# A change to a kernel

A Trainium2 kernel in raw Bass. Each change is traced through the code before it is run; then its result is given, and at the end why.

## The inputs

From the reference program:

~~~python
D_MODEL = 1024
BATCH = 1
SEQ = 512
DEPTH = 2
DEC_BATCH = 1
DEC_SEQ = 64
PAST_LEN = 128
CHUNK = 64
N_PAR_LAYERS = (DEPTH + 1) // 2
N_GM_LAYERS = DEPTH // 2
POOL_WINDOWS = (2, 4, 8, 16)
POOL_GROUPS = 4
POOL_GROUP_DIM = D_MODEL // 8
POOL_WIDTH = POOL_GROUPS * POOL_GROUP_DIM
POOL_STATE = max(POOL_WINDOWS) - 1
N_HEADS = 8
HEAD_DIM = D_MODEL // 16
N_KV_HEADS = 4
Q_PER_KV = N_HEADS // N_KV_HEADS
ATT_WIDTH = N_HEADS * HEAD_DIM
N_IDX_HEADS = 8
IDX_DIM = 64
TOPK_MAX = 256
Q_BLOCK = 128
ROPE_THETA = 500000.0
MIX_WIDTH = POOL_WIDTH + ATT_WIDTH
GM_CHUNK = 128
GM_HALF = D_MODEL
GM_GROUPS = 8
GM_GROUP_DIM = GM_HALF // GM_GROUPS
N_EXPERT_GROUPS = 4
EXPERTS_PER_GROUP = 8
N_EXPERTS = N_EXPERT_GROUPS * EXPERTS_PER_GROUP
TOPK_IN_GROUP = 2
D_EXPERT = D_MODEL // 4
MOE_BLOCK = 128
RMS_EPS = 1e-6
LN_EPS = 1e-5
kernel_name = "hybrid_pool_dsa_gmlp_hmoe_stream_step"
~~~

The reference program's inputs, by name, type and shape:

~~~text
x_prompt: float32 [1, 512, 1024]
x_sample: float32 [1, 64, 1024]
cache_k: float32 [1, 1, 128, 4, 64]
cache_v: float32 [1, 1, 128, 4, 64]
cache_idx_k: float32 [1, 1, 128, 64]
state_pool: float32 [1, 1, 15, 512]
norm_mix: float32 [2, 1024]
norm_ffn: float32 [2, 1024]
norm_final: float32 [1024]
par_w_in: float32 [1, 1024, 2120]
par_pool_w: float32 [1, 4, 128, 128]
par_pool_scale: float32 [1, 512]
par_w_out: float32 [1, 1024, 1024]
gm_w_in: float32 [1, 1024, 2048]
gm_ln_g: float32 [1, 1024]
gm_ln_b: float32 [1, 1024]
gm_ws: float32 [1, 8, 128, 128]
gm_bs: float32 [1, 8, 128]
gm_w_out: float32 [1, 1024, 1024]
moe_router_group: float32 [2, 1024, 4]
moe_router_expert: float32 [2, 1024, 32]
moe_w_gate: float32 [2, 32, 1024, 256]
moe_w_up: float32 [2, 32, 1024, 256]
moe_w_down: float32 [2, 32, 256, 1024]
~~~

## The kernel

This version passes the check below. Parts that the changes do not touch are left out, as marked.

~~~python
from contextlib import ExitStack
import numpy as np
import concourse.bass as bass
from concourse import mybir
F32 = mybir.dt.float32
F32R = mybir.dt.float32r
BF16 = mybir.dt.bfloat16
I32 = mybir.dt.int32
U32 = mybir.dt.uint32
ALU = mybir.AluOpType
ACT = mybir.ActivationFunctionType
AX = mybir.AxisListType
P = 128
D = 1024
C = D // P
TP, TS = 512, 64
T = TP + TS
PAST = 128
ROWS = [P] * (TP // P) + [TS]
T0 = [P * j for j in range(len(ROWS))]
NT = len(ROWS)
PW_ = 512
NG = 4
HIST = 15
# ... lines 25 to 27 left out
QC = QKV // 4
OQ, OK_, OV, OQI, OKI, OWI = 0, 512, 768, 1024, 1536, 1600
NE, EG, NGRP = 32, 8, 4
FE = 256
BLK = 64
PAIRS = NE * BLK // P
MAIN = NE * BLK
NOV = 18
NPB = PAIRS + NOV // 2 + 1
OOB = 1 << 15
# ... lines 38 to 42 left out
LINE = HIST + TP + HIST + TS
XP0, XS0 = HIST, HIST + TP + HIST
HALF = T // 2
SCALE = HD ** -0.5
CON = {}
# ... lines 48 to 54 stand in the diff
def constants():
    con = np.zeros((P, NCON), np.float32)
    def put(name, a):
        lo, hi = CON[name]
        con[:, lo:hi] = a
    put("ident", np.eye(P))
    half = 8
    inv = (np.float32(1.0) / (np.float32(500000.0) ** (np.arange(half, dtype=np.float32) / np.float32(half)))).astype(np.float32)
    pos = np.stack([np.arange(P) + P * j for j in range(4)] + [PAST + np.arange(P)], 1).astype(np.float32)
    ang = (pos[:, :, None] * inv[None, None, :]).astype(np.float32)
    put("cos", np.cos(ang).reshape(P, -1))
    put("sin", np.sin(ang).reshape(P, -1))
    r = np.arange(P)
    put("tri", (r[:, None] <= r[None, :]))
    put("upper", (r[:, None] < r[None, :]))
    put("ones", 1.0)
    e = np.arange(NE)
    put("iota", r)
# ... lines 73 to 83 stand in the diff
    es = ExitStack()
    with es:
        sb = lambda name, shape, dt=F32: es.enter_context(nc.sbuf_tensor(name, shape, dt))
        sem = lambda name: es.enter_context(nc.semaphore(name))
        ps = [es.enter_context(nc.psum_tensor(f"bank{i}", [P, 512], F32)) for i in range(8)]
        dram = lambda name, shape, dt=F32: nc.dram_tensor(name, shape, dt, kind="Internal").ap()
        h_rows = [dram(f"h_rows{l}", [T, D]) for l in range(2)]
        y_rows = [dram(f"y_rows{l}", [2 * T, D]) for l in range(2)]
        x = sb("x", [P, NT, D])
# ... lines 93 to 97 left out
        mid = sb("mid", [P, 7168])
        dw_at = place()
        dw = sb("dw", [P, 2, C, 512])
        gain = sb("gain", [P, D])
        con = sb("con", [P, NCON])
        wr = sb("wr", [P, C, 4 + NE])
        cbf = sb("cbf", [P, 2, P], BF16)
        pscale = sb("pscale", [P, NG])
        st = sb("st", [P, 64])
        eps = sb("eps", [P, 3])
        cell = sb("cell", [1, 6])
        tab = sb("tab", [P, NPB, 2], I32)
# ... lines 110 to 114 left out
        def c_(name, n=None):
            lo, hi = CON[name]
            v = con[:, lo:hi]
            return v.rearrange("p (a b) -> p a b", a=n) if n else v
# ... lines 119 to 136 left out
        kTs = cut(ring, NKV * (PAST + TS)).rearrange("p (a t) -> p a t", a=NKV)
# ... lines 138 to 144 left out
        ut = mid[:, 0:2 * T].rearrange("p (b n) -> p b n", b=2)
        um = mid[:, 2 * T:3 * T]
# ... lines 147 to 150 left out
        hr = mid[:, 0:2048].rearrange("p (b n) -> p b n", b=2)
        row = lambda n, j: mid[:, j * D:(j + 1) * D] if n == 4 else hr[:, j % 2, :]
        sm = mid[:, 2048:4096].rearrange("p (a n) -> p a n", a=4)
# ... lines 154 to 160 stand in the diff
        ta, tb = mid[:, 4728:4728 + LINE], mid[:, 4728 + LINE:4728 + 2 * LINE]
        pool_out = [ta[:, 0:PW_], tb[:, 0:PW_]]
        heads_in = [[R[:, j, lo + P * g:lo + P * (g + 1)] for lo in (OQI, OQ) for g in range(4)] for j in range(NT)]
        rt = mid[:, 6144:6528].rearrange("p (a n) -> p a n", a=4)
        pw = mid[:, 6528:7040].rearrange("p (g n) -> p g n", g=NG)
        sp15 = sb("sp15", [HIST, 512])
        xg = hr
        xT = mid[:, 2048:4096].rearrange("p (b c n) -> p b c n", b=2, c=C)
        yb = mid[:, 4096:6144].rearrange("p (b n) -> p b n", b=2)
        sg, hh = mid[:, 6144:6400], mid[:, 6400:6656]
        hhT = mid[:, 6656:7168].rearrange("p (b c n) -> p b c n", b=2, c=2)
        cb = ring[:, 10240:20480].rearrange("p (j k n) -> p j k n", j=NT, k=2)
        v = mid[:, 2048:7168].rearrange("p (j n) -> p j n", j=NT)
        hTf = ring[:, 0:C * T].rearrange("p (c t) -> p c t", c=C)
        rounded = lambda name, shape, at: nc.alloc_sbuf_tensor_at(name, shape, F32R, offset=at)
        hTl = rounded("hT_low", [P, C, T], ring_at)
# ... lines 177 to 181 left out
        rq = mid[:, 2048:6144]
        rat = [0]
        def rcut(n, k=None):
            w = rq[:, rat[0]:rat[0] + n]
            rat[0] += n
            return w.rearrange("p (j n) -> p j n", j=k) if k else w
        ls = rcut(NT * 36, NT)
        igp = rcut(NT * NGRP, NT)
        mg = rcut(NT, NT)
        igf = rcut(NT, NT)
        lem = rcut(NT * NE, NT)
        me = rcut(NT * 8, NT)
        ie = rcut(NT * 8, NT)
        ief = rcut(NT * 2, NT)
        oh = [rcut(NT * NE, NT) for _ in range(2)]
        mbf = rcut(NT * NE // 2).bitcast(BF16).rearrange("p (j n) -> p j n", j=NT)
        cnt = rcut(NE)
        cnti = rcut(NE).bitcast(I32)
        nov = rcut(NE)
        inc = rcut(NE)
        dlt = rcut(NE)
        slt = rcut(NT * NE, NT)
        slo = [rcut(NT * NE, NT) for _ in range(2)]
        slf = rcut(NT * 2, NT)
        gex = rcut(NT * 4, NT)
        gsm = rcut(NT * 2, NT)
        gdf = rcut(NT * 2, NT)
        ov1 = rcut(NOV * NE, NOV)
# ... lines 210 to 216 stand in the diff
        s_con, s_small, s_xl = sem("con_loaded"), sem("small_loaded"), [sem(f"x_loaded{j}") for j in range(NT)]
        s_cache, s_gain, s_wr = sem("cache_loaded"), sem("gain_loaded"), sem("router_loaded")
        s_dw, s_dwf = [sem(f"dense_loaded{b}") for b in range(2)], sem("dense_used")
# ... lines 220 to 225 stand in the diff
        s_res = sem("residual_added")
        s_pps, s_pev = sem("proj_done"), sem("proj_copied")
        s_dup, s_rope, s_tt, s_te = sem("keys_doubled"), sem("roped"), sem("heads_turned"), sem("heads_copied")
# ... lines 229 to 234 left out
        s_ops = sem("dense_out_done")
        s_lz, s_lg, s_m, s_cnt, s_slot = sem("logits_zeroed"), sem("logits"), sem("choices"), sem("counts"), sem("slots")
# ... lines 237 to 239 left out
        s_tab, s_tabc = sem("slots_inverted"), sem("slot_tab_written")
# ... lines 241 to 276 left out
        logit_bank = (ps[6], ps[4])
# ... lines 278 to 285 left out
        def _(sp):
            def dense(q):
                if q >= 2:
                    sp.wait_ge(s_dwf, q - 1)
                if q == 2:
                    src = a["par_w_in"][0, :, 0:PW_].rearrange("(p c) n -> p c n", c=C)
                elif q < 5:
                    lo = PW_ + order(q)
                    src = a["par_w_in"][0, :, lo:lo + QC].rearrange("(p c) n -> p c n", c=C)
                elif q < 7:
                    src = a["par_w_out"][0, :, (q - 5) * 512:(q - 4) * 512].rearrange("(c p) n -> p c n", c=C)
                elif q < 11:
                    lo = [1024, 1536, 0, 512][q - 7]
                    src = a["gm_w_in"][0, :, lo:lo + 512].rearrange("(p c) n -> p c n", c=C)
                else:
                    src = a["gm_w_out"][0, :, (q - 11) * 512:(q - 10) * 512].rearrange("(c p) n -> p c n", c=C)
                sp.dma_start(dw[:, q % 2, :, 0:src.shape[2]], src).then_inc(s_dw[q % 2], 16)
            def load_gain(n):
                src = [a["norm_mix"][0], a["norm_ffn"][0], a["norm_mix"][1], a["norm_ffn"][1], a["norm_final"]][n]
                if n:
                    sp.wait_ge(s_h, NT * n)
                sp.dma_start(gain[:, :], src.partition_broadcast(P)).then_inc(s_gain, 16)
# ... lines 308 to 315 stand in the diff
                        sp.dma_start(dst[:, k, i], a[w][l, bass.ds(e0 + k, 1)]
                                     .rearrange("e (p c) n -> p (e c) n", c=C)).then_inc(signal, 16)
            def downs(l, e0, dst, signal):
# ... lines 319 to 321 left out
            def store_rows(n, l, tiles=range(NT)):
                for j in tiles:
                    sp.wait_ge(s_h, NT * n + j + 1)
                    sp.dma_start(h_rows[l][T0[j]:T0[j] + ROWS[j], :], row(n, j)[0:ROWS[j], :]).then_inc(s_hst[j % 2], 16)
# ... lines 326 to 376 left out
            sp.dma_start(x[0:TS, 4, :], a["x_sample"][0]).then_inc(s_xl[4], 16)
# ... lines 378 to 398 left out
            for o, lo, w in ((2, OK_, 256), (3, OV, 256), (4, OKI, 64)):
# ... lines 400 to 402 left out
                sp.dma_start(dst, R[0:TS, 4, lo:lo + w]).then_inc(s_kvo, 16)
# ... lines 404 to 431 left out
            sp.dma_start(out[10][0, 0], v[0:TS, 4, :]).then_inc(s_gvo, 16)
# ... lines 433 to 450 left out
            for j in range(NT):
                sp.wait_ge(s_h, 4 * NT + j + 1)
                dst = out[0][0, T0[j]:T0[j] + P, :] if j < 4 else out[1][0]
                sp.dma_start(dst, row(4, j)[0:ROWS[j], :]).then_inc(s_hst[j % 2], 16)
            sp.wait_ge(s_hst[0], 16 * 9)
            sp.wait_ge(s_hst[1], 16 * 6)
# ... lines 457 to 459 left out
        def _(pool):
            done = [0]
            def link(ins):
# ... lines 463 to 469 stand in the diff
            pool.memset(line[:, :, 0:HIST], 0.0).then_inc(s_pz, 1)
            link(pool.memset(index[:, 0, 0:P], 0.0))
            pool.memset(index[0:64, 0, 64:P], FAR).then_inc(s_m0, 1)
# ... lines 473 to 475 left out
            for g in range(NG):
                src, w = line[:, g, :], 1
                for i in range(g + 1):
                    dst = (ta, tb)[i % 2]
                    w *= 2
                    link(pool.tensor_tensor(dst[:, w - 1:LINE], src[:, w - 1:LINE], src[:, w - 1 - w // 2:LINE - w // 2], ALU.add))
                    src = dst
                dst = (ta, tb)[(g + 1) % 2]
                pool.tensor_tensor(dst[:, XP0:XP0 + 16], src[:, XP0:XP0 + 16], c_("rcnt", NG)[:, g, :], ALU.mult)
                link(pool.tensor_scalar(dst[:, XP0 + 16:LINE], src[:, XP0 + 16:LINE], 1.0 / w, None, ALU.mult))
# ... lines 486 to 488 left out
            def carry(signal, to, before):
                pool.wait_ge(signal, before)
                pool.tensor_tensor(cell[:, to:to + 1], cell[:, 4:5], cell[:, 5:6], ALU.add).then_inc(signal, 1)
            def take_index(dst, l, i, n):
                pool.tensor_copy(dst, tab[:, bass.ds(i, 1), :].rearrange("p a v -> p (a v)")).then_inc(s_cry[l], 1)
# ... lines 494 to 512 left out
            def hT_low(j, written, before):
                pool.wait_ge(written, before + j + 1)
                cols = slice(T0[j], T0[j] + ROWS[j])
                pool.tensor_tensor(hTl[:, :, cols], hTf[:, :, cols], hTh[:, :, cols].bitcast(F32), ALU.subtract).then_inc(s_hl, 1)
            for l in range(2):
# ... lines 518 to 524 stand in the diff
                    gather(l, i + 2, b, 2 * i + 2, i + 1)
                    scatter(l, i, b, 2 * i + 3)
                with pool.Fori(0, PAIRS // 2 - 1) as r:
# ... lines 528 to 534 left out
                with pool.If(npairs > 0):
                    pool.tensor_tensor(cell[:, 2 * l + 1:2 * l + 2], cell[:, 4:5], cell[:, 5:6], ALU.add).then_inc(o_cry[l], 1)
                    pool.wait_ge(s_sc[l][0], 16 * PAIRS // 2)
                    pool.nop().then_inc(o_fr[l], 1)
                    with pool.Fori(0, npairs) as m:
                        pool.wait_ge(o_t[l], m + 1)
                        carry(o_cry[l], 2 * l + 1, 7 * m + 1)
                        pool.tensor_copy(gix[:, 0, :], tab[:, bass.ds(m + PAIRS + 1, 1), :].rearrange("p a v -> p (a v)")).then_inc(o_cry[l], 1)
# ... lines 543 to 547 left out
                        pool.tensor_copy(six[:, 0, :], tab[:, bass.ds(m + PAIRS, 1), :].rearrange("p a v -> p (a v)")).then_inc(o_cry[l], 1)
# ... lines 549 to 557 left out
                for b in range(2):
                    pool.wait_ge(s_sc[l][b], 16 * PAIRS // 2)
                pool.wait_ge(o_xg[l], 16)
# ... lines 561 to 567 stand in the diff
        @block.scalar
        def _(act):
            def copy(dst, src, scale=1.0):
                return act.activation(dst, src, ACT.Copy, scale=scale)
            def split(q):
                act.wait_ge(s_dw[q % 2], 16 * (q // 2 + 1))
                if q == 8:
                    act.wait_ge(s_res, 15)
                elif q > 8:
                    act.wait_ge(s_dwf, q - 1)
                for k in range(2):
                    copy(high[q - 7][:, 4 * k:4 * k + 4, :], dw[:, q % 2, 4 * k:4 * k + 4, :]).then_inc(s_hi, 1)
            def turned(j, dsts, low=None, at=None):
                low = 2 * (j % 2) if low is None else low
                at = T0[j] if at is None else at
                for dst in dsts:
                    for k in range(2):
                        ins = copy(dst[:, 4 * k:4 * k + 4, at:at + ROWS[j]],
                                   ps[low + k][:, :].rearrange("p (c t) -> p c t", c=4)[:, :, 0:ROWS[j]])
                return ins
            def square(n, j, before):
                if n == 0:
                    act.wait_ge(s_xl[j], 16)
                else:
                    act.wait_ge(s_res, before)
                act.activation(junk[0:ROWS[j], :], x[0:ROWS[j], j, :], ACT.Square, scale=D ** -0.5,
                               accum_out=st[0:ROWS[j], j:j + 1]).then_inc(s_ssq, 1)
# ... lines 595 to 616 stand in the diff
            norm(0)
            def proj_copy(q, j):
                n = UNIT["proj", q, j]
                acc = unit_bank(n)
                act.wait_ge(s_pps, n + 1)
                if ROWS[j] == P:
                    copy(R[:, j, order(q):order(q) + QC], acc[:, 0:QC]).then_inc(s_pev, 1)
                else:
                    h = QC // 2
                    copy(R[0:TS, j, order(q):order(q) + h], acc[0:TS, 0:h])
                    copy(R[0:TS, j, order(q) + h:order(q) + QC], acc[TS:P, 0:h]).then_inc(s_pev, 1)
            def heads_turned(j):
# ... lines 629 to 631 left out
                copy(qT[:, :, T0[j]:T0[j] + ROWS[j]], b0[:, :, 0:ROWS[j]], -SCALE)
                dst = kT[:, :, T0[j]:T0[j] + P] if j < 4 else kTs[:, :, PAST:PAST + TS]
                copy(dst, b1[:, :, 0:ROWS[j]]).then_inc(s_te, 1)
            for task in tasks:
                if task[0] == "proj":
                    proj_copy(task[1], task[2])
                elif task[0] == "pool":
# ... lines 639 to 642 left out
                    if m % 2 == 0:
                        copy(line[:, g, XP0:XP0 + HALF], acc[:, 0:HALF]).then_inc(s_pev, 1)
                    else:
                        copy(line[:, g, XP0 + HALF:XP0 + TP], acc[:, 0:TP - HALF])
                        copy(line[:, g, XS0:LINE], acc[:, TP - HALF:HALF]).then_inc(s_pev, 1)
                elif task[0] == "state":
# ... lines 649 to 651 left out
                    copy(pool_out[task[1]][0:HIST, :], unit_bank(n)[0:HIST, :]).then_inc(s_pev, 1)
# ... lines 653 to 664 left out
                elif task[0] == "turn":
# ... lines 666 to 672 left out
                    if i == 0:
                        copy(kiTs[:, 0:PAST], b0[:, 0, :])
                        copy(line[:, :, XS0 - HIST:XS0], ps[0][:, 128:192].rearrange("p (g n) -> p g n", g=4)[:, :, 0:HIST])
                        copy(kTs[:, :, 0:PAST], b1).then_inc(s_te, 1)
                    else:
# ... lines 678 to 680 left out
                        copy(dst, b1[:, 0, 0:ROWS[j]]).then_inc(s_te, 1)
# ... lines 682 to 689 left out
            def exp(u):
# ... lines 691 to 693 left out
                act.activation(sm[0:r, u % 4, 0:n], sm[0:r, u % 4, 0:n], ACT.Exp, bias=st[0:r, 20 + u % 4:21 + u % 4],
                               scale=-1.0, accum_out=st[0:r, 10 + u % 4:11 + u % 4]).then_inc(s_ex, 1)
            def probsT(u):
# ... lines 697 to 702 left out
                src, dst = (z.rearrange("p (c n) -> p c n", c=4) for z in (ps[u % 2][:, :], pT[:, u % 2, :]))
                if b < 4:
                    copy(dst[:, 0:b + 1, :], src[:, 0:b + 1, :]).then_inc(s_pte, 1)
                else:
                    copy(dst[:, 0, 0:TS], src[:, 0, 0:TS])
                    copy(dst[0:TS, 1, 0:TS], src[0:TS, 1, 0:TS]).then_inc(s_pte, 1)
            def heads(g):
                b, k = g // NKV, g % NKV
                act.wait_ge(s_pv, 2 * g + 2)
                copy(heads_in[b][4 + k][:, 0:ROWS[b]], ps[4][:, 0:ROWS[b]]).then_inc(s_oe, 1)
            exp(0)
            exp(1)
            for g in range(NP2):
# ... lines 716 to 725 left out
                if g >= 8:
                    j = g // 4 - 2
                    if g % 4 == 0:
                        square(1, j, 2 * j + 2)
                    elif g % 4 == 2:
                        hT_copy(1, j, 0)
# ... lines 732 to 739 stand in the diff
                act.activation(gsm[:, :, 1:2], gdf[:, :, 0:1], ACT.Exp).then_inc(s_ge, 1)
                def turned(i, b, first=False):
                    act.wait_ge(s_xt, i + 1 + PAIRS * l)
                    if not first:
                        act.wait_ge(s_gud, i - 1 + PAIRS * l)
                    for k in range(2):
                        ins = copy(xT[:, b, 4 * k:4 * k + 4, :], ps[k][:, :].rearrange("p (c t) -> p c t", c=4))
                    ins.then_inc(s_xte, 1)
                def rest(i, b, g, first=False, last=False):
# ... lines 749 to 757 left out
                    copy(yb[:, b, 512:1024], ps[7][:, :]).then_inc(s_yea, 1)
# ... lines 759 to 769 left out
                with act.If(npairs > 0):
                    with act.Fori(0, npairs) as m:
# ... lines 772 to 779 left out
                        copy(yb[:, 0, 512:1024], ps[7][:, :]).then_inc(o_y[l], 1)
# ... lines 781 to 793 left out
            def v_roots():
                act.wait_ge(s_va, NT)
                act.activation(st[:, 46:51], st[:, 37:46:2], ACT.Sqrt, bias=eps[:, 1:2]).then_inc(s_vr, 1)
# ... lines 797 to 803 left out
            def gated_high(n):
                act.wait_ge(s_gu, n + 1)
                copy(gTh[:, n, :], ut[:, n % 2, :]).then_inc(s_gth, 1)
# ... lines 807 to 821 left out
        def _(dve):
            done = [0]
            def link(ins):
                done[0] += 1
                ins.then_inc(s_dc, 1)
                dve.wait_ge(s_dc, done[0])
            def inverse_root(r, square, root, e, dst):
                link(dve.reciprocal(dst, root))
                link(dve.scalar_tensor_tensor(st[0:r, 60:61], square, e, dst, ALU.add, ALU.mult))
                link(dve.tensor_scalar(st[0:r, 60:61], st[0:r, 60:61], dst, 3.0, ALU.mult, ALU.subtract))
                link(dve.scalar_tensor_tensor(dst, st[0:r, 60:61], -0.5, dst, ALU.mult, ALU.mult))
            def norm_tile(n, j):
# ... lines 834 to 845 stand in the diff
                for j in range(NT):
                    if j + 1 < NT:
                        first(j + 1)
                    norm_tile(n, j)
            def rope(j, lo, nh, dup, dst_n):
# ... lines 851 to 853 left out
                co = cos[0:r, j, :].unsqueeze(1).to_broadcast([r, nh, 8])
                si = sin[0:r, j, :].unsqueeze(1).to_broadcast([r, nh, 8])
                t = [rt[0:r, k, 0:nh * 8].rearrange("p (h d) -> p h d", h=nh) for k in range(4)]
                dve.tensor_tensor(t[0], x1, co, ALU.mult)
                dve.tensor_tensor(t[1], x2, si, ALU.mult)
                dve.tensor_tensor(t[2], x2, co, ALU.mult)
                link(dve.tensor_tensor(t[3], x1, si, ALU.mult))
                dve.tensor_tensor(x1, t[0], t[1], ALU.subtract)
                link(dve.tensor_tensor(x2, t[2], t[3], ALU.add))
# ... lines 863 to 866 left out
            dve.tensor_copy(cbf[:, 0, :], c_("upper"))
            dve.tensor_copy(cbf[:, 1, :], c_("ones")).then_inc(s_bf, 1)
            norm(0, lambda j: None)
            dve.wait_ge(s_cache, 64)
            dve.tensor_copy(kdc[:, 0, :].rearrange("p (b n) -> p b n", b=2), kic.unsqueeze(1).to_broadcast([P, 2, HD]))
# ... lines 872 to 887 left out
            def index_add(b, lo=0, hi=NIH):
                r, n = ROWS[b], nkeys(b)
                acc = index[0:r, b, 0:n]
                for h in range(lo, hi):
# ... lines 892 to 894 left out
                    if h == 0:
                        dve.tensor_scalar(acc, rl[0:r, u % 8, 0:n], wi, None, ALU.mult).then_inc(s_ia, 1)
                    else:
                        dve.scalar_tensor_tensor(acc, rl[0:r, u % 8, 0:n], wi, acc, ALU.mult, ALU.add).then_inc(s_ia, 1)
                    dve.wait_ge(s_ia, u + 1)
            def top_k(b):
# ... lines 901 to 907 left out
                dve.tensor_scalar(acc, acc, 0.5 * (NEG_SEL + NEG_ADM), FAR, ALU.is_gt, ALU.mult).then_inc(s_mb, 1)
# ... lines 909 to 921 left out
            def masked(u):
# ... lines 923 to 931 left out
                dve.tensor_tensor_reduce(sm[0:r, u % 4, 0:n], ps[2 + u % 2][0:r, 0:n], index[0:r, b, 0:n], 1.0, 3.0e38,
                                         ALU.add, ALU.min, st[0:r, 20 + u % 4:21 + u % 4]).then_inc(s_sm, 1)
            def normed(u):
# ... lines 935 to 938 left out
                dve.tensor_scalar(sm[0:r, u % 4, 0:n], sm[0:r, u % 4, 0:n], st[0:r, 56 + u % 2:57 + u % 2], None,
                                  ALU.mult).then_inc(s_pr, 1)
            def tile_add(n):
                j, hf = n // 2, n % 2
# ... lines 943 to 946 left out
                if r == P:
                    dve.tensor_tensor(xs, xs, acc[0:r, :], ALU.add).then_inc(s_res, 1)
                else:
                    dve.tensor_tensor(xs[:, 0:256], xs[:, 0:256], acc[0:r, 0:256], ALU.add)
                    dve.tensor_tensor(xs[:, 256:512], xs[:, 256:512], acc[r:P, 0:256], ALU.add).then_inc(s_res, 1)
            masked(0)
            masked(1)
            for g in range(NP2):
# ... lines 955 to 961 left out
                elif g == 4:
# ... lines 963 to 965 left out
                elif g % 4 == 2:
                    tile_add(2 * (g // 4 - 1))
                elif g >= 8 and g % 4 == 0:
                    tile_add(2 * (g // 4 - 2) + 1)
                elif g >= 8 and g % 4 == 1:
                    norm_tile(1, g // 4 - 2)
# ... lines 972 to 978 stand in the diff
                dve.memset(ps[4][64:P, 144:180], 0.0).then_inc(s_lz, 1)
                dve.wait_ge(s_gain, 16 * (2 * k + 2))
                for n in range(2 * NT):
                    hf, j = n // NT, n % NT
                    r = ROWS[j]
# ... lines 984 to 995 stand in the diff
                link(dve.tensor_scalar(igp, lg4, 0.0, float(NGRP), ALU.is_lt, ALU.mult))
                link(dve.tensor_tensor(igp, igp, c_("iota")[:, 0:NGRP].unsqueeze(1).to_broadcast([P, NT, NGRP]), ALU.add))
                link(dve.tensor_reduce(igf, igp, AX.X, ALU.min))
                link(dve.tensor_tensor(lem, bc("egrp"), igf.to_broadcast([P, NT, NE]), ALU.not_equal))
                link(dve.scalar_tensor_tensor(lem, lem, NEG, ls[:, :, 4:36], ALU.mult, ALU.add))
# ... lines 1001 to 1008 left out
                for k in range(2):
                    ins = dve.tensor_tensor(oh[k], bc("iota"), ief[:, :, k:k + 1].to_broadcast([P, NT, NE]), ALU.is_equal)
                link(ins)
                dve.tensor_tensor(mbf, oh[0], oh[1], ALU.add).then_inc(s_m, 1)
                dve.wait_ge(s_cnt, l + 1)
                link(dve.tensor_scalar(cnti, ps[5][:, 160:192], float(BLK - 1), None, ALU.add))
                link(dve.tensor_scalar(cnti, cnti, 6, None, ALU.logical_shift_right))
                link(dve.tensor_scalar(nov, cnti, -1.0, 0.0, ALU.add, ALU.max))
                link(dve.tensor_tensor_scan(inc, c_("ones")[:, 0:NE], nov, 0.0, ALU.mult, ALU.add))
                link(dve.tensor_tensor(dlt, inc, nov, ALU.subtract))
                link(dve.tensor_scalar(dlt, dlt, float(BLK), float(MAIN - BLK), ALU.mult, ALU.add))
                link(dve.tensor_tensor(dlt, dlt, c_("base"), ALU.subtract))
                pp = ps[5][:, 0:160].rearrange("p (j n) -> p j n", j=NT)
                link(dve.scalar_tensor_tensor(slt, pp, float(BLK), dlt.unsqueeze(1).to_broadcast([P, NT, NE]), ALU.is_ge, ALU.mult))
                link(dve.tensor_tensor(slt, slt, pp, ALU.add))
                link(dve.tensor_tensor(slt, slt, bc("base"), ALU.add))
                for k in range(2):
                    ins = dve.tensor_tensor(slo[k], slt, oh[k], ALU.mult)
                link(ins)
                for k in range(2):
                    ins = dve.tensor_reduce(slf[:, :, k:k + 1], slo[k], AX.X, ALU.add)
# ... lines 1030 to 1033 left out
                link(dve.tensor_scalar(slhi[:, 0], slhi[:, 0], 7, None, ALU.logical_shift_right))
                link(dve.tensor_copy(slh, slhi))
                dve.tensor_tensor(ohl, c_("iota").unsqueeze(1).to_broadcast([P, 2 * NT, P]),
# ... lines 1037 to 1050 stand in the diff
                link(dve.tensor_copy(ov2[:, NOV:NOV + 1], inc[:, NE - 1:NE]))
                link(dve.tensor_scalar(ov2[:, NOV + 1:NOV + 2], inc[:, NE - 1:NE], 1.0, None, ALU.add))
                link(dve.tensor_copy(ovf[:, :], ov2))
                dve.tensor_scalar(ovf[:, NOV + 1:NOV + 2], ovf[:, NOV + 1:NOV + 2], 1, None, ALU.logical_shift_right).then_inc(s_ovf, 1)
                dve.wait_ge(s_ge, l + 1)
                link(dve.tensor_reduce(gdf[:, :, 0:1], gex, AX.X, ALU.add))
                link(dve.tensor_scalar(gdf[:, :, 1:2], gsm[:, :, 1:2], 1.0, None, ALU.add))
                link(dve.tensor_tensor(gdf[:, :, 0:1], gdf[:, :, 0:1], gdf[:, :, 1:2], ALU.mult))
                link(dve.reciprocal(gates[:, :, 0:1], gdf[:, :, 0:1]))
                dve.tensor_tensor(gates[:, :, 1:2], gates[:, :, 0:1], gsm[:, :, 1:2], ALU.mult).then_inc(s_gat, 1)
                dve.wait_ge(s_gat, l + 1)
            def experts(l):
                def pair(i, b, g, first=False):
# ... lines 1064 to 1066 left out
                    dve.tensor_tensor(hh, sg, ps[2 + b][:, FE:2 * FE], ALU.mult).then_inc(s_hh, 1)
# ... lines 1068 to 1082 left out
                with dve.If(npairs > 0):
                    with dve.Fori(0, npairs) as m:
                        dve.wait_ge(o_sg[l], m + 1)
                        dve.tensor_tensor(hh, sg, ps[2][:, FE:2 * FE], ALU.mult).then_inc(o_h[l], 1)
# ... lines 1087 to 1093 left out
            def combine(l, j):
# ... lines 1095 to 1098 left out
                dve.scalar_tensor_tensor(x[0:r, j, :], cb[0:r, j, 1, :], gates[0:r, j, 1:2], x[0:r, j, :],
                                         ALU.mult, ALU.add).then_inc(s_res, 1)
# ... lines 1101 to 1114 left out
            for j in range(NT):
# ... lines 1116 to 1120 left out
                dve.bn_aggr(st[0:r, 36 + 2 * j:38 + 2 * j], st[0:r, 24:36]).then_inc(s_va, 1)
                dve.wait_ge(s_va, j + 1)
                dve.scalar_tensor_tensor(v[0:r, j, :], v[0:r, j, :], st[0:r, 36 + 2 * j:37 + 2 * j], lng[0:r, :], ALU.subtract, ALU.mult).then_inc(s_vc, 1)
# ... lines 1124 to 1131 left out
            for j in range(NT):
                r = ROWS[j]
                dve.scalar_tensor_tensor(v[0:r, j, :], v[0:r, j, :], st[0:r, 51 + j:52 + j], lnb[0:r, :], ALU.mult, ALU.add).then_inc(s_ln, 1)
            def gate(n):
# ... lines 1136 to 1140 left out
                dve.tensor_tensor(um[:, 0:TP].rearrange("p (j t) -> p j t", j=4), ps[lo][:, :].rearrange("p (j t) -> p j t", j=4),
                                  gbT[:, n, :].unsqueeze(1).to_broadcast([P, 4, P]), ALU.add)
                dve.tensor_tensor(um[:, TP:T], ps[lo + 1][:, 0:TS], gbT[:, n, 0:TS], ALU.add).then_inc(s_mxe, 1)
                dve.wait_ge(s_mxe, n + 1)
                dve.wait_ge(s_gev, 2 * NT + n + 1)
                dve.tensor_tensor(ut[:, n % 2, :], ut[:, n % 2, :], um, ALU.mult).then_inc(s_gu, 1)
# ... lines 1147 to 1155 left out
        def _(pe):
            def turn(dst, src, k):
                return pe.transpose(dst, src, ident[0:k, 0:k])
            def norm_turn(n, j, low=None):
                r = ROWS[j]
                pe.wait_ge(s_h, NT * n + j + 1)
# ... lines 1162 to 1170 stand in the diff
            norm_turn(0, 1)
            def split_product(acc, q, j, hi, lo, ready=None):
                cols = slice(T0[j], T0[j] + ROWS[j])
                for c in range(C):
                    if ready is not None:
                        pe.wait_ge(ready, c + 1)
                    for n, (left, right) in enumerate(((hi, high[q - 7]), (hi, dwl[:, q % 2]), (lo, high[q - 7]))):
                        ins = pe.matmul(acc, left[:, c, cols], right[:, c, :],
                                        start=(c == 0 and n == 0), stop=(c == C - 1 and n == 2))
                return ins
            def plain_steps(bank, q, j, w, left, signal, n):
                r = ROWS[j]
                for c in range(C):
                    for k in range(1 if r == P else 2):
                        acc = bank[:, 0:w] if r == P else bank[64 * k:64 * k + 64, 0:w // 2]
                        cols = dw[:, q % 2, c, 0:w] if r == P else dw[:, q % 2, c, k * w // 2:(k + 1) * w // 2]
                        ins = pe.matmul(acc, left(c), cols, start=(c == 0), stop=(c == C - 1))
# ... lines 1188 to 1193 left out
            def proj_steps(q, j):
# ... lines 1195 to 1197 left out
                if q == 0:
                    pe.wait_ge(s_ht, j + 1)
# ... lines 1200 to 1215 left out
            for task in tasks:
# ... lines 1217 to 1236 left out
                elif task[0] == "state":
                    k, n = task[1], UNIT[task]
                    pe.wait_ge(s_pev, max(n - 3, UNIT["pool", 7] + 1))
                    for g in range(NG):
                        src = line[:, g, XP0 + TP - HIST:XP0 + TP] if k == 0 else line[:, g, LINE - HIST:LINE]
# ... lines 1242 to 1254 left out
                elif task[0] == "turn":
# ... lines 1256 to 1258 left out
                    if i == 0:
                        pe.wait_ge(s_ht, NT)
                        pe.wait_ge(s_dup, 1)
                        turn(ps[0][:, 0:P], kdc[:, 0, :], P)
                        for g in range(NG):
                            turn(ps[0][:, P + 16 * g:P + 16 * g + HIST], sp15[:, g * P:(g + 1) * P], HIST)
                            ins = turn(ps[1][:, g * P:(g + 1) * P], kdc[:, 1 + g, :], P)
                    elif i < 6:
# ... lines 1267 to 1269 left out
                        for k in range(4):
                            turn(ps[0][:, k * P:k * P + r], R[0:r, j, OQI + k * P:OQI + (k + 1) * P], r)
                        ins = turn(ps[1][:, 0:r], kdi[0:r, j % 2, :], r)
# ... lines 1273 to 1275 left out
                else:
# ... lines 1277 to 1282 left out
                    lo = 64 * (h % 2)
                    keys = kiTs if b == 4 else kiT
                    pe.matmul(ps[2 + u % 2][0:ROWS[b], 0:nkeys(b)], qiT[lo:lo + 64, h // 2, T0[b]:T0[b] + ROWS[b]],
# ... lines 1286 to 1300 stand in the diff
                if g:
                    pe.wait_ge(s_sm, 2 * g)
                else:
                    pe.wait_ge(s_ie, 4 * NIH)
                keys = kTs if b == 4 else kT
                for i in range(2):
                    lo = 64 * i
                    pe.matmul(ps[2 + i][0:ROWS[b], 0:nkeys(b)], qT[lo:lo + 64, k, T0[b]:T0[b] + ROWS[b]],
                              keys[lo:lo + 64, k, 0:nkeys(b)], start=True, stop=True).then_inc(s_s, 1)
            def chunks(b):
                if b == 4:
                    return [(P, vc[:, :]), (TS, R[0:TS, 4, OV:OV + 256])]
                return [(P, R[:, c, OV:OV + 256]) for c in range(b + 1)]
            def probs_turn(g):
# ... lines 1315 to 1319 left out
                if g >= 8 and g % 4 == 3:
                    pe.wait_ge(s_ht, NT + g // 4 - 1)
                for u in (2 * g, 2 * g + 1):
                    pe.wait_ge(s_pr, u + 1)
                    for c, (k, _) in enumerate(chunks(b)):
                        ins = turn(ps[u % 2][0:k, c * P:c * P + r], sm[0:r, u % 4, c * P:c * P + k], r)
# ... lines 1326 to 1341 left out
            def out_steps(n):
                j, hf = n // 2, n % 2
# ... lines 1344 to 1347 left out
                if n >= 2:
                    pe.wait_ge(s_res, n - 1)
# ... lines 1350 to 1362 left out
            for g in range(NP2):
# ... lines 1364 to 1372 left out
                if g >= 8 and g % 4 == 2:
                    norm_turn(1, g // 4 - 2, 0)
                elif g >= 8 and g % 4 == 3:
                    logits(0, g // 4 - 2)
            for n in (8, 9):
# ... lines 1378 to 1386 stand in the diff
                    q, r = 5 + 6 * k + hf, ROWS[j]
                    if j == 0:
                        dense_ready(q)
                    if n in (0, 2):
                        pe.wait_ge(s_gev, 2 * NT + C - 1 + n // 2)
                    if n >= 3:
                        pe.wait_ge(s_res, 15 * k + n - 2)
                    split_product(out_bank(n)[0:r, :], q, j, gTh, gTl, None if n else s_gtl).then_inc(s_ops, 1)
                    if j == NT - 1:
                        pe.wait_ge(s_ops, 10 * k + n + 1)
                        pe.nop().then_inc(s_dwf, 1)
                    if n > NT + 1:
# ... lines 1399 to 1407 stand in the diff
                for j in range(NT):
                    for i in range(j + 1):
                        k, r = ROWS[i], ROWS[j]
# ... lines 1411 to 1414 left out
                                    start=(i == 0), stop=(i == NT - 1))
                ins.then_inc(s_cnt, 1)
                pe.wait_ge(s_slot, l + 1)
# ... lines 1418 to 1424 stand in the diff
                def turn_rows(b):
                    for c in range(C):
                        ins = turn(ps[c // 4][:, (c % 4) * P:(c % 4 + 1) * P], xg[:, b, c:D:C], P)
# ... lines 1428 to 1434 left out
                def turn_hidden():
                    for c in range(2):
                        ins = turn(ps[4][:, c * P:(c + 1) * P], hh[:, c:FE:2], P)
                    return ins
                def down(b, w):
                    for c in range(2):
                        for hf in range(2):
                            for k in range(2):
                                ins = pe.matmul(ps[6 + hf][64 * k:64 * k + 64, :], hhT[:, b, c, 64 * k:64 * k + 64],
                                                w[:, k, c, hf * 512:hf * 512 + 512], start=(c == 0), stop=(c == 1))
# ... lines 1445 to 1496 left out
            route(0)
            experts(0)
            norm_turn(2, 0)
# ... lines 1500 to 1506 stand in the diff
            def gm_in(n):
                q, j = 7 + n // NT, n % NT
# ... lines 1509 to 1519 left out
            def u_in(n):
                q, cols = 9 + n // 4, slice(n % 4 * P, (n % 4 + 1) * P)
# ... lines 1522 to 1524 left out
                for c in range(C):
                    for i, (w, rows) in enumerate(((high[q - 7], hTh), (dwl[:, q % 2], hTh), (high[q - 7], hTl))):
                        for k in range(2):
                            ins = pe.matmul(ps[u_bank(n) + k][:, 0:HALF], w[:, c, cols], rows[:, c, k * HALF:(k + 1) * HALF],
# ... lines 1529 to 1576 left out
~~~

## The check

Each version is built for the chip and then run in the instruction-level simulator with its race detector on. The run must end, and the outputs must be finite and agree with the reference within bounds. A version can fail by a data race, a semaphore race, a deadlock, NaN or inf, wrong values, a read of memory that it has not written, or a refusal by the build. The simulator fills memory that was never written with NaN and refuses most reads of bytes that still belong to an earlier tile. The race detector takes semaphore waits and drains, with what follows from them, as order. Queue order serves between TensorE's matmuls and transposes, except in the row-tile case below; on another engine it does not order a compute instruction's write after an earlier compute instruction's read, whatever the distance. It also counts as data races, when nothing orders them, two engines on one PSUM bank and 32-partition quadrant, reads included; two matmuls from different row tiles of one tiling mode into one bank and quadrant; and two Pool instructions in which different Q7 cores both read or both write the same 16 partitions, the cores being counted from each operand's start partition. A wait on an engine's compute instruction covers its earlier compute instructions. Most reads of SBUF or PSUM bytes last written under another tensor's name are refused, padding included.

## Change 1, to the kernel above

~~~diff
--- before.py
+++ after.py
@@ -48,7 +48,7 @@
 _at = 0
 for _name, _w in [("ident", P), ("cos", NT * 8), ("sin", NT * 8), ("tri", P), ("upper", P), ("ones", P),
                   ("iota", P), ("egrp", NE), ("base", NE), ("rcnt", NG * 16),
-                  ("parts", 8 * NT)]:
+                  ("parts", 4 * NT)]:
     CON[_name] = (_at, _at + _w)
     _at += _w
 NCON = _at
@@ -73,11 +73,10 @@
     put("egrp", e // EG)
     put("base", e * BLK)
     put("rcnt", np.concatenate([1.0 / np.minimum(np.arange(16) + 1, 2 << g) for g in range(NG)]))
-    parts = np.zeros((P, 2, NT, 2, 2), np.float32)
+    parts = np.zeros((P, 2, NT, 2), np.float32)
     for j in range(NT):
         for k in range(2):
-            parts[:, 0, j, k, 0], parts[:, 1, j, k, 0] = T0[j] - OOB, r
-            parts[:, 0, j, k, 1], parts[:, 1, j, k, 1] = 2 * T0[j] - OOB, 2 * r + k
+            parts[:, 0, j, k], parts[:, 1, j, k] = 2 * T0[j] - OOB, 2 * r + k
     put("parts", parts.reshape(P, -1))
     return con
 def build(nc, a, out):
@@ -154,7 +153,8 @@
         pT = mid[:, 4096:5120].rearrange("p (a n) -> p a n", a=2)
         kd = mid[:, 5120:6144].rearrange("p (b a n) -> p b a n", b=2, a=4)
         hTn = mid[:, 5120:6144].rearrange("p (c t) -> p c t", c=C)
-        junk = mid[:, 6144:7168]
+        junk = mid[:, 6144:6656].bitcast(BF16)
+        hT4 = mid[:, 6656:7168].rearrange("p (c t) -> p c t", c=C)
         ckr = mid[:, 2048:2304]
         dT = mid[:, 0:4 * T].rearrange("p (g t) -> p g t", g=NG)
         line = mid[:, 2304:2304 + NG * LINE].rearrange("p (g t) -> p g t", g=NG)
@@ -210,7 +210,7 @@
         ov2 = rcut(NOV + 2)
         ohl = rcut(NT * P).bitcast(BF16).rearrange("p (a n) -> p a n", a=2 * NT)
         ohh = rcut(2 * NT * NPB, 2 * NT)
-        sval = rcut(4 * NT * NPB).bitcast(BF16).rearrange("p (h a q v) -> p h a q v", h=2, a=2 * NT, q=NPB)
+        sval = rcut(2 * NT * NPB).bitcast(BF16).rearrange("p (h a q) -> p h a q", h=2, a=2 * NT)
         slh = rcut(2 * 2 * NT).rearrange("p (h a) -> p h a", h=2)
         slhi = rcut(2 * 2 * NT).bitcast(I32).rearrange("p (h a) -> p h a", h=2)
         assert rat[0] <= 4096
@@ -220,6 +220,8 @@
         s_pwl, s_gml = sem("pool_w_loaded"), sem("gmlp_small_loaded")
         s_ssq, s_h, s_tp, s_ht = sem("squares"), sem("rows_normed"), sem("rows_turned"), sem("hT_written")
         s_eps = sem("eps_set")
+        s_gx, s_rt4, s_rc4 = sem("last_rows_by_gain"), sem("last_rows_turned"), sem("last_rows_copied")
+        TURNS = (0, NT, 2 * NT - 1, 3 * NT - 1)
         s_hi, s_lo, s_hl = sem("weights_high"), sem("weights_low"), sem("hT_low_written")
         s_rs, s_va, s_vr, s_vc = sem("rstd"), sem("v_stats"), sem("v_rstd"), sem("v_centred")
         s_hst = [sem(f"rows_stored{b}") for b in range(2)]
@@ -308,8 +310,8 @@
             def load_router(l):
                 if l:
                     sp.wait_ge(s_lg, 1)
-                sp.dma_start(wr[:, :, 0:4], a["moe_router_group"][l].rearrange("(p c) n -> p c n", c=C)).then_inc(s_wr, 16)
-                sp.dma_start(wr[:, :, 4:36], a["moe_router_expert"][l].rearrange("(p c) n -> p c n", c=C)).then_inc(s_wr, 16)
+                sp.dma_start(wr[:, :, 0:4], a["moe_router_group"][l].rearrange("(c p) n -> p c n", c=C)).then_inc(s_wr, 16)
+                sp.dma_start(wr[:, :, 4:36], a["moe_router_expert"][l].rearrange("(c p) n -> p c n", c=C)).then_inc(s_wr, 16)
             def gate_ups(l, e0, dst, signal, ks=(0, 1)):
                 for k in ks:
                     for i, w in enumerate(("moe_w_gate", "moe_w_up")):
@@ -463,7 +465,7 @@
                 done[0] += 1
                 ins.then_inc(s_pc, 1)
                 pool.wait_ge(s_pc, done[0])
-            pool.memset(st[:, 36:46], 1.0).then_inc(s_eps, 1)
+            pool.memset(st[:, 18:46], 1.0).then_inc(s_eps, 1)
             pool.memset(eps[:, 0:1], 1e-6).then_inc(s_eps, 1)
             pool.memset(eps[:, 1:2], 1e-5).then_inc(s_eps, 1)
             link(pool.memset(cell[:, :], 0.0))
@@ -518,7 +520,8 @@
                 pool.wait_ge(s_tabc, l + 1)
                 for b in range(2):
                     pool.wait_ge(s_hst[b], 16 * ((3 - b) * (l + 1)))
-                pool.wait_ge(s_tp, NT * (2 * l + 2))
+                pool.wait_ge(s_tp, (2 * NT - 1) * (l + 1))
+                pool.wait_ge(s_rt4, 2 * (l + 1))
                 gather(l, 0, 0, 0)
                 gather(l, 1, 1, 1)
                 def step(i, b):
@@ -561,7 +564,7 @@
                 pool.nop().then_inc(s_moe[l], 1)
                 if l == 0:
                     for j in range(NT):
-                        hT_low(j, s_ht, 2 * NT)
+                        hT_low(j, s_ht, TURNS[2])
                     pool.wait_ge(s_lo, 2)
                     for q in range(8, 13):
                         weights_low(q)
@@ -595,22 +598,29 @@
                 act.wait_ge(s_ssq, NT * n + j + 1)
                 act.activation(st[0:ROWS[j], 5 + j:6 + j], st[0:ROWS[j], j:j + 1], ACT.Sqrt, bias=eps[0:ROWS[j], 0:1]).then_inc(s_rs, 1)
             def hT_copy(n, j, low=None):
-                act.wait_ge(s_tp, NT * n + j + 1)
+                act.wait_ge(s_tp, TURNS[n] + j + 1)
                 if n in (1, 3):
                     turned(j, (hTn,), low, 0).then_inc(s_ht, 1)
                 else:
                     turned(j, (hTh, hTf) if n == 2 else (hT,), low).then_inc(s_ht, 1)
+            def last_copy(l, hf):
+                act.wait_ge(s_rt4, 2 * l + hf + 1)
+                copy(hT4[:, 4 * hf:4 * hf + 4, :], ps[hf][:, :].rearrange("p (c t) -> p c t", c=4)[:, :, 0:TS]).then_inc(s_rc4, 1)
             def norm(n):
                 before = lambda j: [0, 10, 15, 25, 30][n] - NT + j + 1
                 ahead = n % 2 == 0
                 if ahead:
                     square(n, 0, before(0))
                 for j in range(NT):
+                    if n == 3 and j == NT - 1:
+                        last_copy(1, 0)
                     if not ahead:
                         square(n, j, before(j))
                     elif j + 1 < NT:
                         square(n, j + 1, before(j + 1))
-                    if n < 4:
+                    if n == 3 and j == NT - 1:
+                        last_copy(1, 1)
+                    elif n < 4:
                         hT_copy(n, j)
             act.wait_ge(s_eps, 3)
             act.activation(eps[:, 2:3], eps[:, 0:1], ACT.Sqrt)
@@ -732,8 +742,9 @@
             act.activation(eps[:, 2:3], eps[:, 0:1], ACT.Sqrt)
             square(1, 3, 8)
             hT_copy(1, 3, 2)
+            last_copy(0, 0)
             square(1, 4, 10)
-            hT_copy(1, 4, 0)
+            last_copy(0, 1)
             def experts(l):
                 act.wait_ge(s_nrm4, l + 1)
                 act.activation(gex[:, :, :], ls[:, :, 0:4], ACT.Exp)
@@ -834,12 +845,23 @@
                 r = ROWS[j]
                 dve.wait_ge(s_rs, NT * n + j + 1)
                 inverse_root(r, st[0:r, j:j + 1], st[0:r, 5 + j:6 + j], 1e-6, st[0:r, 14 + j:15 + j])
+                if n in (1, 3) and j == NT - 1:
+                    dve.wait_ge(s_gx, n + 1)
+                    dve.wait_ge(s_rt4, n + 1)
+                    dve.tensor_scalar(row(n, j)[0:r, :], row(n, j)[0:r, :], st[0:r, 14 + j:15 + j], None, ALU.mult).then_inc(s_h, 1)
+                    return
                 if j >= 2 and n < 4:
-                    dve.wait_ge(s_tp, NT * n + j - 1)
+                    dve.wait_ge(s_tp, TURNS[n] + j - 1)
                 if j >= 2 and n in (1, 3):
                     dve.wait_ge(s_hst[j % 2], 16 * ((3 - j % 2) * (n // 2) + j // 2))
                 dve.scalar_tensor_tensor(row(n, j)[0:r, :], x[0:r, j, :], st[0:r, 14 + j:15 + j], gain[0:r, :],
                                          ALU.mult, ALU.mult).then_inc(s_h, 1)
+            def last_by_gain(n, hf):
+                cols = slice(hf * 512, hf * 512 + 512)
+                if hf == 0:
+                    dve.wait_ge(s_tp, TURNS[n] + 3)
+                    dve.wait_ge(s_hst[0], 16 * (3 * (n // 2) + 2))
+                dve.tensor_tensor(row(n, 4)[0:TS, cols], x[0:TS, 4, cols], gain[0:TS, cols], ALU.mult).then_inc(s_gx, 1)
             def norm(n, first):
                 first(0)
                 dve.wait_ge(s_gain, 16 * (n + 1))
@@ -972,7 +994,9 @@
             tile_add(7)
             norm_tile(1, 3)
             tile_add(8)
+            last_by_gain(1, 0)
             tile_add(9)
+            last_by_gain(1, 1)
             norm_tile(1, 4)
             def dense_out(k):
                 dve.wait_ge(s_gev, 2 * NT + C)
@@ -984,12 +1008,17 @@
                     dve.wait_ge(s_ops, 10 * k + n + 1)
                     xs = x[0:r, j, hf * 512:hf * 512 + 512]
                     dve.tensor_tensor(xs, xs, out_bank(n)[0:r, :], ALU.add).then_inc(s_res, 1)
+                    if n == 2 * NT - 1:
+                        last_by_gain(3, 1)
                     if hf:
                         norm_tile(2 * k + 1, j)
+                    if n == 2 * NT - 2:
+                        last_by_gain(3, 0)
             def route(l):
                 bc = lambda name: c_(name)[:, 0:NE].unsqueeze(1).to_broadcast([P, NT, NE])
                 dve.wait_ge(s_lg, l + 1)
-                link(dve.tensor_copy(ls, logit_bank[l][:, 0:180].rearrange("p (j n) -> p j n", j=NT)))
+                dve.tensor_copy(ls[:, 0:4, :], logit_bank[l][:, 0:144].rearrange("p (j n) -> p j n", j=4))
+                link(dve.tensor_scalar(ls[:, 4, :], logit_bank[l][:, 144:180], st[:, 18:19], None, ALU.mult))
                 lg4 = ls[:, :, 0:NGRP]
                 link(dve.tensor_reduce(mg, lg4, AX.X, ALU.max))
                 link(dve.tensor_tensor(lg4, lg4, mg.to_broadcast([P, NT, NGRP]), ALU.subtract))
@@ -1037,14 +1066,13 @@
                                   slh[:, 1].unsqueeze(2).to_broadcast([P, 2 * NT, P]), ALU.is_equal)
                 link(dve.tensor_tensor(ohh, c_("iota")[:, 0:NPB].unsqueeze(1).to_broadcast([P, 2 * NT, NPB]),
                                        slh[:, 0].unsqueeze(2).to_broadcast([P, 2 * NT, NPB]), ALU.is_equal))
-                parts = c_("parts", 2).rearrange("p h (a v) -> p h a v", v=2)
+                parts = c_("parts", 2)
                 for h in range(2):
-                    for k in range(2):
-                        ins = dve.tensor_tensor(sval[:, h, :, :, k], ohh, parts[:, h, :, k:k + 1].to_broadcast([P, 2 * NT, NPB]), ALU.mult)
+                    ins = dve.tensor_tensor(sval[:, h], ohh, parts[:, h].unsqueeze(2).to_broadcast([P, 2 * NT, NPB]), ALU.mult)
                 ins.then_inc(s_slot, 1)
                 dve.wait_ge(s_tab, l + 1)
-                dve.tensor_scalar(tab[:, :, :], ps[5][:, 192:192 + 2 * NPB].rearrange("p (q v) -> p q v", v=2), float(OOB), None,
-                                  ALU.add).then_inc(s_tabc, 1)
+                link(dve.tensor_scalar(tab[:, :, 1], ps[5][:, 192:192 + NPB], float(OOB), None, ALU.add))
+                dve.tensor_scalar(tab[:, :, 0], tab[:, :, 1], 1, None, ALU.logical_shift_right).then_inc(s_tabc, 1)
                 link(dve.tensor_tensor(ov1, c_("iota")[:, 0:NOV].unsqueeze(2).to_broadcast([P, NOV, NE]), inc.unsqueeze(1).to_broadcast([P, NOV, NE]), ALU.is_ge))
                 link(dve.tensor_reduce(ov2[:, 0:NOV].unsqueeze(2), ov1, AX.X, ALU.add))
                 link(dve.tensor_scalar(ov2[:, 0:NOV], ov2[:, 0:NOV], float(NE - 1), None, ALU.min))
@@ -1162,9 +1190,10 @@
                 if low is None:
                     low = 2 * (j % 2)
                     if j >= 2:
-                        pe.wait_ge(s_ht, NT * n + j - 1)
+                        pe.wait_ge(s_ht, TURNS[n] + j - 1)
                 for c in range(C):
-                    ins = turn(ps[low + c // 4][:, (c % 4) * P:(c % 4) * P + r], row(n, j)[0:r, c:D:C], r)
+                    src = row(n, j)[0:r, c * P:(c + 1) * P] if n in (1, 3) else row(n, j)[0:r, c:D:C]
+                    ins = turn(ps[low + c // 4][:, (c % 4) * P:(c % 4) * P + r], src, r)
                 ins.then_inc(s_tp, 1)
             pe.wait_ge(s_con, 16)
             norm_turn(0, 0)
@@ -1286,15 +1315,32 @@
                               keys[lo:lo + 64, 0:nkeys(b)], start=True, stop=True).then_inc(s_is, 1)
             def logits(l, i):
                 r = ROWS[i]
-                pe.wait_ge(s_ht, NT * (2 * l + 1) + i + 1)
+                pe.wait_ge(s_ht, TURNS[2 * l + 1] + i + 1)
                 if i == 0:
                     pe.wait_ge(s_wr, 32 * (l + 1))
                     pe.wait_ge(s_lz, l + 1)
                 for c in range(C):
-                    ins = pe.matmul(logit_bank[l][0:r, 36 * i:36 * i + 36], hTn[:, c, 0:r], wr[:, c, :],
-                                    start=(c == 0), stop=(c == C - 1))
-                if i == NT - 1:
+                    pe.matmul(logit_bank[l][0:r, 36 * i:36 * i + 36], hTn[:, c, 0:r], wr[:, c, :],
+                              start=(c == 0), stop=(c == C - 1))
+            def last_turn(l, hf):
+                pe.wait_ge(s_gx, 2 * l + hf + 1)
+                if hf == 0:
+                    pe.wait_ge(s_ht, TURNS[2 * l + 1] + 3)
+                for c in range(4):
+                    ins = turn(ps[hf][:, c * P:c * P + TS], row(2 * l + 1, 4)[0:TS, (4 * hf + c) * P:(4 * hf + c + 1) * P], TS)
+                ins.then_inc(s_rt4, 1)
+            def last_logits(l, hf):
+                pe.wait_ge(s_rc4, 2 * l + hf + 1)
+                for c in range(4 * hf, 4 * hf + 4):
+                    ins = pe.matmul(logit_bank[l][0:TS, 144:180], hT4[:, c, :], wr[:, c, :], start=(c == 0), stop=(c == C - 1))
+                if hf:
                     ins.then_inc(s_lg, 1)
+            def last_tiles(l):
+                last_turn(l, 0)
+                logits(l, 3)
+                last_turn(l, 1)
+                last_logits(l, 0)
+                last_logits(l, 1)
             def scores(g):
                 b, k = g // NKV, g % NKV
                 pe.wait_ge(s_te, 7 + b)
@@ -1378,9 +1424,7 @@
                 for _ in out_steps(n):
                     pass
             norm_turn(1, 3, 2)
-            logits(0, 3)
-            norm_turn(1, 4, 0)
-            logits(0, 4)
+            last_tiles(0)
             def dense_out(k):
                 for n in range(2 * NT):
                     hf, j = n // NT, n % NT
@@ -1399,9 +1443,7 @@
                         logits(k, j - 2)
                     if n > NT:
                         norm_turn(2 * k + 1, j - 1)
-                logits(k, NT - 2)
-                norm_turn(2 * k + 1, NT - 1)
-                logits(k, NT - 1)
+                last_tiles(k)
             def route(l):
                 pe.wait_ge(s_m, l + 1)
                 pe.wait_ge(s_bf, 1)
@@ -1418,7 +1460,7 @@
                 for i in range(2 * NT):
                     for h in range(2):
                         r = ROWS[i // 2]
-                        ins = pe.matmul(ps[5][:, 192:192 + 2 * NPB], ohl[0:r, i, :], sval[0:r, h, i].rearrange("p q v -> p (q v)"),
+                        ins = pe.matmul(ps[5][:, 192:192 + NPB], ohl[0:r, i, :], sval[0:r, h, i],
                                         start=(i == 0 and h == 0), stop=(i == 2 * NT - 1 and h == 1))
                 ins.then_inc(s_tab, 1)
             def experts(l):
@@ -1500,7 +1542,7 @@
             norm_turn(2, 1)
             def ws_turn():
                 pe.wait_ge(s_gml, 48)
-                pe.wait_ge(s_ht, 3 * NT)
+                pe.wait_ge(s_ht, TURNS[3])
                 for g in range(8):
                     ins = turn(ps[g // 4][:, (g % 4) * P:(g % 4 + 1) * P], wsr[:, g, :], P)
                 ins.then_inc(s_wst, 1)
~~~

### Trace

**Step 1. The hunks in order.**
- `parts` shrinks from 8·NT to 4·NT columns. Only the value 2·row+k survives.
- `junk` becomes bf16 at mid 6144:6656, and a new `hT4` takes mid 6656:7168.
- `sval` is halved.
- New semaphores `s_gx`, `s_rt4`, `s_rc4` appear, with `TURNS = (0, 5, 9, 14)`.
- The router loads change to `(c p)`.
- The Pool memset widens to `st[:, 18:46]`.
- The Pool gather waits become 9(l+1) on `s_tp` and 2(l+1) on `s_rt4`; `hT_low` counts from TURNS[2].
- ScalarE gains `last_copy`, called in `norm(3)` and after `hT_copy(1, 3, 2)`.
- VectorE `norm_tile` gets an early-return branch for tile 4 of norms 1 and 3. `last_by_gain` is added and called at four places.
- `route` scales tile 4's logits by `st[:, 18:19]`.
- `tab` is built from one value and a shift.
- TensorE: contiguous slices for norms 1 and 3, plus `last_turn`, `last_logits`, `last_tiles`. The slot matmul is narrowed, and `ws_turn` waits for TURNS[3].

**Step 2. parts, sval, tab.** The new shape is 2·NT·2 = 20 = 4·NT. `sval` holds 2·NT·NPB words, which is 4·NT·NPB bf16 elements = 2·(2·NT)·NPB. Low parts 2r+k are at most 255, exact in bf16. High parts 2·T0−32768 are multiples of 256 of magnitude at most 128·256, also exact. Column 1 becomes 2·token+k. It is finished under `link(...)` before the shift reads it, so column 0 is the token. An unused slot gives 32768 and 16384; the latter is still far above T = 576. The gather's bound itself is left out.

**Step 3. Router order.** With `(c p)`, partition p of chunk c holds feature 128c+p. `norm_turn` for n in (1, 3) turns columns `c * P:(c + 1) * P`, and `last_turn` covers chunks 0–3 and 4–7 the same way. Weights and rows agree, and norms 0 and 2 keep `c:D:C`.

**Step 4. Turn counts.** Norm 0 gives 5 turns, norm 1 gives 4 (total 9), norm 2 gives 5 (14), norm 3 gives 4 (18). The gather waits of 9 and 18 match, and `TURNS[3]` = 14 marks the end of norm 2. In `dense_out`, n = 6..9 turns tiles 0..3 and n = 7..9 runs logits 0..2; `last_tiles` adds logits 3 and tile 4. No count is missing.

**Step 5. Can the last tile deadlock?** VectorE runs `tile_add(8)`, `last_by_gain(1,0)`, `tile_add(9)`, `last_by_gain(1,1)`, and `norm_tile(1,4)`, which waits for `s_gx` ≥ 2 and `s_rt4` ≥ 2. TensorE reaches the second turn after logits 3, which needs only `hT_copy(1,3)`. ScalarE runs `last_copy(0,0)`, `square(1,4)`, `last_copy(0,1)`. Every edge points backwards, so no cycle forms. For l = 1 the values are 4 and 4, and `last_by_gain(3,0)` comes at n = 8, before the n = 9 add that `square(3,4)` needs. It also runs through.

**Step 6. st column 18 on partitions 64–127.** `norm_tile` writes only `st[0:64, 18:19]`. The upper half is read by `tensor_scalar(ls[:, 4, :], ..., st[:, 18:19])`. The memset now covers it with 1.0. ScalarE waits for `s_eps` 3 before its squares, and VectorE waits for `s_rs`, so the memset precedes the first write of column 18. That operand is initialised and ordered.

**Step 7. PSUM banks of the last tile.** `last_turn(l, 0)` waits for `s_ht` ≥ TURNS+3, so tile 2's copy has left banks 0 and 1 (low = 0), while tile 3 uses banks 2 and 3. `last_copy` waits for `s_rt4` before reading. `last_logits` follows `logits(l,3)` on the same queue and starts its own group, so the earlier finished columns keep their data.

**Step 8. hT4 and row(n,4).** `hT4` is 8·64 = 512 words, clear of the 512-word bf16 `junk`. `row(1,4)` is `hr[:, 0, :]`, which tile 2 used. `last_by_gain` with hf = 0 waits for `s_tp` ≥ 8 and `s_hst[0]` ≥ 32, so both the turn and the store of tile 2 are over. The in-place scaling waits for `s_rt4`, so TensorE's reads are over too. The buffers being written are free.

**Step 9. Who wrote the x that `last_by_gain` reads?** The operand is `x[0:TS, 4, cols]`. Just before it, `tile_add(8)` ends with `dve.tensor_tensor(xs[:, 256:512], xs[:, 256:512], acc[r:P, 0:256], ALU.add).then_inc(s_res, 1)`, where xs is x tile 4, columns 0:512. Is there a VectorE wait covering that add? The waits in between are `s_tp` ≥ 8 and `s_hst[0]` ≥ 32. Both follow from tile 2's normalisation, long before `tile_add(8)`. Neither depends on `s_res`.

For hf = 1 the gap is plainer. `tile_add(9)` writes columns 512:1024 and increments `s_res`. The next VectorE instruction is `dve.tensor_tensor(row(n, 4)[0:TS, cols], x[0:TS, 4, cols], ...)`, and the hf = 1 path has no wait at all. In `dense_out` at n = 9, `dve.tensor_tensor(xs, xs, out_bank(n)[0:r, :], ALU.add).then_inc(s_res, 1)` is followed directly by `last_by_gain(3, 1)` on the same columns. By contrast `last_by_gain(3,0)` reads columns written at n = 4, and `norm_tile(3,3)` has since waited for an `s_rs` that follows from later `s_res` counts, so that one is ordered.

**Step 10. Does queue order serve here?** The Trainium skill's VectorE page says that the drain does not make a same-engine read-after-write safe, and that the tail of a tile just written was measured stale without a semaphore. Between compute instructions the check accepts queue order only between TensorE's matmuls and transposes, the row-tile case apart. The old path read x only in `norm_tile`, after `s_rs`, which depends on ScalarE's `square` waiting for `s_res`. The new reads bypass that chain. Elsewhere dependent VectorE operations are closed by `link` or an explicit wait, such as `dve.wait_ge(s_ia, u + 1)`. The left-out lines of `tile_add` stand before its adds, so they cannot order the read after them.

**Step 11. Weighing.** Arithmetic, counts, initialisation and banks close. The unordered write-then-read of x tile 4 on VectorE remains at `last_by_gain(1,0)`, `(1,1)` and `(3,1)`. It does not depend on the schedule, since no wait exists on any path. Values in a serial simulation may well come out right, so the race detector is expected to be first to object, at `last_by_gain(1,0)` after `tile_add(8)`. The forecast is a data race.

Verdict before the run: it fails with a data race (chance of passing: 14 in 100).

### Result

The version failed with a data race.

~~~text
RaceCondition: Single-core race (core 0)
READ(x) without proper synchronization with prior op WRITE(x) which is DVE instruction #439, but this READ is only synchronized with DVE instructions through #437.
Prior Instruction I-2895 : DVE TensorTensor wait:S[dense_out_done]>=9 out=[dt.float32@x_set+4096:[[5120, 64], [1, 256]]] in=[dt.float32@x_set+4096:[[5120, 64], [1, 256]], dt.float32@bank7_set:[[512, 64], [1, 256]]] op=AluOpType.add 
[cut]
~~~

## Trying a fix

Step 9 found it: DVE #439 is the first add of `tile_add(8)` (`dense_out_done` >= 9, x offset 4096), and `last_by_gain(1, 0)` is ordered only through #437. All four calls need the `s_res` count of their add: 9, 10, 20, 25. One wait in `last_by_gain` supplies them.

~~~diff
--- before.py
+++ after.py
@@ -862,4 +862,5 @@
                     dve.wait_ge(s_tp, TURNS[n] + 3)
                     dve.wait_ge(s_hst[0], 16 * (3 * (n // 2) + 2))
+                dve.wait_ge(s_res, 9 + hf if n == 1 else 20 + 5 * hf)
                 dve.tensor_tensor(row(n, 4)[0:TS, cols], x[0:TS, 4, cols], gain[0:TS, cols], ALU.mult).then_inc(s_gx, 1)
             def norm(n, first):
~~~

Each counted increment sits on a VectorE add earlier in the same queue, so no wait can block, and the second add of a split tile covers the first. Counts agree with `square`, which waits for 10 and 25 on tile 4. The remaining risk is a second fault hidden behind this one, in the left-out gather bounds, the bank choice or the reuse of `mid`; the printed waits around these close. Chance of passing: 82 in 100.

The patched version passed the check.

The pass confirms that the race is gone; the patched version was not run on a chip. The patch cures the fault and keeps the early products. "All four calls need" is too wide as a reason for a wait: `last_by_gain(3, 0)` was already ordered through `norm_tile(3, 3)` and its `s_rs`, so its wait for 20 is redundant. The waits at the other three calls were not tested singly.

## Why change 1 failed

The rule comes from the check: on VectorE only a wait or drain, with what follows from it, orders a read after an earlier write. In the kernel before the change, x was read in `norm_tile` after `s_rs`, which follows from `square` waiting on `s_res`.

Harm on a chip is unclear. The Trainium skill's VectorE page says that a same-engine read-after-write is not safe and measured a stale tail, but also that one intervening operation removes it. A second add stands between the first add of `tile_add(8)` and `last_by_gain(1, 0)`, which starts at column 0 and reaches the newest columns, 256 to 511, last.

The trace in hindsight. The forecast of the trace was right, and step 9 decided it, rightly clearing `last_by_gain(3,0)` as well. One sentence there is too strong: "Neither depends on `s_res`". The turn and the store of tile 2 follow its `square`, which waits for `s_res` 6; what is missing is the count 9. Step 10 supplied the checker's rule. The message points at the first add of `tile_add(8)`, columns 0:256, whereas step 9 quoted the second; both lie in the columns read.

Recounted: turns 5, 9, 14, 18; `parts` 20 columns; `hT4` 512 words. The left-out lines of `tile_add` stand before its adds, so the finding holds. The patched version settles the doubts on deadlock, banks and the table arithmetic for the simulator only.

To carry over. When a change adds a read of bytes that the same engine, TensorE apart, wrote earlier, look for a drain, or for a wait that counts the write, a later compute instruction of that engine, or something that follows from one of them. A wait that follows only from work before the write does not cover it.
